# A change to a kernel

A Trainium2 kernel in raw Bass. Each change is traced through the code before it is run; then its result is given, and at the end why.

## The inputs

From the reference program:

~~~python
D_MODEL = 1024
BATCH = 1
SEQ = 512
DEPTH = 2
GRID_W = 64
CTX_LEN = 256
HEAD_DIM = 64
N_GROUPS = 4
GROUP_WIDTH = D_MODEL // N_GROUPS
MIX_WIDTH = N_GROUPS * GROUP_WIDTH
N_HEADS = GROUP_WIDTH // HEAD_DIM
N_KV_HEADS = N_HEADS // 2
KV_WIDTH = N_KV_HEADS * HEAD_DIM
WIN = 128
BLOCK = 128
NA_ROWS = 8
NA_COLS = 16
HGRN_CHUNK = 64
D_FF = 256 * ((8 * D_MODEL // 3 + 255) // 256)
CONV_W = 3
ROPE_BASE = 10000.0
ALPHA = (2 * DEPTH) ** 0.25
BETA = (8 * DEPTH) ** -0.25
EPS = 1e-6
IN_SPLIT = (GROUP_WIDTH, KV_WIDTH, KV_WIDTH,
            GROUP_WIDTH, KV_WIDTH, KV_WIDTH,
            GROUP_WIDTH, GROUP_WIDTH, GROUP_WIDTH, GROUP_WIDTH, GROUP_WIDTH,
            GROUP_WIDTH, GROUP_WIDTH, GROUP_WIDTH)
IN_WIDTH = sum(IN_SPLIT)
kernel_name = 'hybrid_parallel_groups_dit_block'
_drawn_inputs = setup_inputs
def setup_inputs(seed: int = 0) -> dict:
    key = jax.random.key(seed)
    ks = jax.random.split(key, 19)
    f32 = jnp.float32
    nrm = lambda k, shape, s: jax.random.normal(k, shape, f32) * s
    return {
        'x': nrm(ks[0], (BATCH, SEQ, D_MODEL), 1.0),
        'c': nrm(ks[1], (BATCH, D_MODEL), 1.0),
        'ctx': nrm(ks[2], (BATCH, CTX_LEN, D_MODEL), 1.0),
        'c_ctx': nrm(ks[3], (D_MODEL,), 1.0),
        'w_mod': nrm(ks[4], (DEPTH, D_MODEL, 6 * D_MODEL), 0.5 * D_MODEL ** -0.5),
        'b_mod': nrm(ks[5], (DEPTH, 6 * D_MODEL), 0.02),
        'w_in': nrm(ks[6], (DEPTH, D_MODEL, IN_WIDTH), D_MODEL ** -0.5),
        'w_out': nrm(ks[7], (DEPTH, MIX_WIDTH, D_MODEL), BETA * MIX_WIDTH ** -0.5),
        'ln_g': 1.0 + nrm(ks[8], (DEPTH, 2, D_MODEL), 0.02),
        'ln_b': nrm(ks[9], (DEPTH, 2, D_MODEL), 0.02),
        'attn_sink': nrm(ks[10], (DEPTH, N_HEADS), 1.0),
        'qk_norm': 1.0 + nrm(ks[11], (DEPTH, 2, HEAD_DIM), 0.02),
        'hgrn_lb_logits': nrm(ks[12], (2, DEPTH, GROUP_WIDTH), 1.0),
        'hgrn_onorm': 1.0 + nrm(ks[13], (DEPTH, GROUP_WIDTH), 0.02),
        'na_rpb': nrm(ks[14], (DEPTH, N_HEADS, 2 * NA_ROWS - 1, 2 * NA_COLS - 1), 0.1),
        'ffn_w_up': nrm(ks[15], (DEPTH, D_MODEL, 2 * D_FF), D_MODEL ** -0.5),
        'ffn_conv_w': nrm(ks[16], (DEPTH, CONV_W, 2 * D_FF), CONV_W ** -0.5),
        'ffn_conv_b': nrm(ks[17], (DEPTH, 2 * D_FF), 0.02),
        'ffn_w_down': nrm(ks[18], (DEPTH, D_FF, D_MODEL), BETA * D_FF ** -0.5),
    }
def setup_inputs(seed=0):
    import zlib
    import numpy as np
    out = dict(_drawn_inputs(seed))
    spreads = {}
    factors = {'ctx': 6.257,
     'c_ctx': 2.754,
     'b_mod': 5.721,
     'attn_sink': 64.0,
     'qk_norm': 8.0,
     'hgrn_lb_logits': 8.0,
     'hgrn_onorm': 47.695,
     'na_rpb': 64.0,
     'ffn_conv_b': 8.0}
    for name, (base, spread) in spreads.items():
        noise = np.random.default_rng([zlib.crc32(name.encode()), seed]).standard_normal(out[name].shape)
        drawn = base * np.exp(spread * noise) if base else spread * noise
        out[name] = jnp.asarray(drawn.astype(out[name].dtype))
    for name, factor in factors.items():
        out[name] = (out[name] * factor).astype(out[name].dtype)
    return out
~~~

## The kernel

This version passes the check below. Parts that the changes do not touch are left out, as marked.

~~~python
import concourse.bass as bass
from concourse import mybir
from contextlib import ExitStack
import math
D_MODEL, SEQ, CTX, DEPTH = 1024, 512, 256, 2
P = 128
KT = D_MODEL // P
TOK = SEQ + CTX
NLT, NCT = SEQ // P, CTX // P
NT = NLT + NCT
HEADS, HD = 4, 64
D_FF = 256 * ((8 * D_MODEL // 3 + 255) // 256)
FT = D_FF // P
# ... lines 14 to 16 left out
NEG = -1e30
LEVELS = 7
GRID_W, NA_ROWS, NA_COLS = 64, 8, 16
BIAS_ROWS = 2 * NA_ROWS - 2
SLOT = 2048
RING = 3
ACT_LEVELS = 2
KDN = 4
DN_GROUPS = -(-FT // KDN)
QA, KVA, QB, KVB, QC, IC, FCF, FCB, GC, QD, KD, VD = range(12)
FEATURE = (QC, FCF, FCB, QD, KD)
LATENT_ONLY = (QA, QB, QC, GC, QD)
MOD_FIRST = 8
def slot_parts(l, s):
    ctx = l + 1 < DEPTH or s not in LATENT_ONLY
# ... lines 32 to 55 stand in the diff
    m = units + 1 - first
# ... lines 57 to 69 stand in the diff
            u.append(("up", l, j, 0))
            for _ in range(mods_behind(j)):
# ... lines 72 to 77 left out
STREAM = list(dict.fromkeys(USES))
# ... lines 79 to 88 stand in the diff
        holder[place] = n
# ... lines 90 to 103 stand in the diff
    with stack:
        H = sb("H", NT * D_MODEL)
        X = sb("X", KT * TOK)
        U = sb("U", 21504)
        W = sb("W", 9984)
        WR = sb("WR", RING * SLOT)
# ... lines 110 to 116 left out
        XH = nc.alloc_sbuf_tensor_at("XH", [P, KT * TOK], f32r, offset=starts["X"])
        XL = nc.alloc_sbuf_tensor_at("XL", [P, KT * TOK], f32r, offset=starts["U"] + 4 * FT * TOK)
        EU = nc.alloc_sbuf_tensor_at("EU", [P, 21504], f32r, offset=starts["U"])
# ... lines 120 to 125 stand in the diff
        x3 = X[:, :].rearrange("p (k t) -> p k t", k=KT)
        xh3 = XH[:, :].rearrange("p (k t) -> p k t", k=KT)
        xl3 = XL[:, :].rearrange("p (k t) -> p k t", k=KT)
        whole = lambda e: (e[:, 0:2 * TOK], e[:, 2 * TOK:ENTRY])
# ... lines 130 to 162 left out
        pick = SC[:, 99:101]
# ... lines 164 to 170 stand in the diff
        rss = ST[:, 220:236]
# ... lines 172 to 192 left out
        lnp_of = lambda m: W[:, 1536:3584] if m % 2 else U[:, FT * TOK - 2048:FT * TOK]
# ... lines 194 to 202 left out
        nsink = ST[:, 236:244].rearrange("p (l h) -> p l h", l=DEPTH)
# ... lines 204 to 210 stand in the diff
        e_lb = sem("e_lb")
        halves = sem("halves")
        bias_in = sem("bias_in")
        ln_in = sem("ln_in")
# ... lines 215 to 223 left out
        tp_lat = sem("tp_lat")
# ... lines 225 to 230 stand in the diff
        xc_low = sem("xc_low")
        h_scaled = sem("h_scaled")
        h_ready = sem("h_ready")
        folded = sem("folded")
        x_lat = sem("x_lat")
        x_ctx = sem("x_ctx")
# ... lines 237 to 241 left out
        acts_low = sem("acts_low")
        rows_low = sem("rows_low")
        tile_used = sem("tile_used")
        job_sum = sem("job_sum")
        job_act = sem("job_act")
        roped = sem("roped")
        rot_tp = sem("rot_tp")
# ... lines 249 to 286 left out
        acc_sum = sem("acc_sum")
# ... lines 288 to 291 left out
        ln_done = sem("ln_done")
# ... lines 293 to 305 left out
        jobs = []
# ... lines 307 to 329 left out
        jobs_of = [[j for j in jobs if j.l == l] for l in range(DEPTH)]
        own_of = [[j for j in js if j.at is None] for js in jobs_of]
# ... lines 332 to 369 left out
        beside = {}
# ... lines 371 to 442 left out
        for key in STREAM:
# ... lines 444 to 468 left out
        ctx_before = [KT * sum(s[2] for s in stages[:m]) for m in range(5)]
        res = [(l, i) for l in range(DEPTH) for i in range(2)]
        tiles_before = [sum(tiles(l) for l, _ in res[:m]) for m in range(5)]
        def ga_before(m):
            return sum(4 if has_ctx(l) else 2 for l, _ in res[:m])
        def rope_end(l):
            return sum(j.rope for j in jobs if j.l <= l)
# ... lines 476 to 489 left out
        k_tiles = [[] for _ in res]
        n_q = n_used = 0
        for m, (l, i) in enumerate(res):
            total = FT if i else KT
            for n in range(2):
                single = KT - 4 if i == 0 else (FT - 2, FT - 6)[n]
                for k in range(total):
# ... lines 497 to 504 left out
                    q.key = ("down" if i else "out", l, n, k // KDN)
                    q.entry = entries[i][q.i % len(entries[i])]
# ... lines 507 to 517 stand in the diff
        def wait_all(eng, *pairs):
# ... lines 519 to 523 left out
        def unit_end(l):
            us = [u for u in units if u.l <= l]
            return len(us), sum(u.out for u in us), sum(u.state for u in us)
# ... lines 527 to 533 stand in the diff
            return bank(2 + n % 4)
        def lat_bank(m, k):
            return bank((0, 1, 6, 7)[k % 4] if m == 0 else (4 if m % 2 else 6) + k % 2)
        def ctx_bank(m, k):
            return bank((6, 6, 4)[m] + k % 2, 256)
        restored = [tiles(0), NLT, NLT]
        def restored_by(m):
            return sum(restored[:m])
# ... lines 542 to 547 left out
        def _(sp):
            for dst, src in ((PR[:, 0:1312], params), (CN[:, :], consts), (W[:, 0:2 * LEVELS * 64], masks)):
# ... lines 550 to 571 stand in the diff
                    rows = slice(32 * (k % 4), 32 * (k % 4) + 32)
                    mm = pe.matmul(mod_bank(n)[rows, 0:256], cond[:, k, :], wk[:, k, :],
# ... lines 574 to 587 left out
                mm.then_inc(mod_sum, 1)
# ... lines 589 to 595 stand in the diff
                    pe.wait_ge(xd_raw if k % 2 else x_raw, (k - 4) // 2 + 1)
                for t in range(NLT):
                    if m > 0 and k == 0:
                        pe.wait_ge(ln_done, tiles_before[m - 1] + t + 1)
# ... lines 600 to 606 stand in the diff
                    pe.wait_ge(freed, count + k - 1)
                if m > 0 and k == 0:
                    pe.wait_ge(ln_done, tiles_before[m])
                for t in range(NCT):
                    mm = pe.transpose(ctx_bank(m, k)[:, t * P:(t + 1) * P], h3[:, NLT + t, k * P:(k + 1) * P], ident)
                mm.then_inc(tp_ctx, 1)
# ... lines 613 to 622 left out
            def turn_all(m):
                for k in range(KT + 1):
                    if k < KT:
# ... lines 626 to 631 stand in the diff
                        n = MOD_FIRST + j.mac - 1
# ... lines 633 to 661 stand in the diff
                        pe.wait_ge(roped, q.r + 1)
# ... lines 663 to 913 left out
        def _(act):
# ... lines 915 to 923 left out
            def copy_mod(n):
# ... lines 925 to 927 left out
# ... lines 928 to 946 stand in the diff
                            act.wait_ge(x_val, KT * l + k + 1)
                            act.activation(xh3[:, k, 0:SEQ], xv[:, k % 2, :], ACT.Copy).then_inc(x_high, 1)
                        if with_ctx and k >= 1:
                            act.wait_ge(xc_val, k)
                            act.activation(xh3[:, k - 1, SEQ:TOK], xvc[:, (k - 1) % 2, :], ACT.Copy).then_inc(xc_high, 1)
            def take_projections(l, js):
# ... lines 953 to 959 stand in the diff
                        act.wait_ge(job_sum, j.sum)
                        ps3 = bank(j.bank).rearrange("p (i c) -> p i c", i=2)
                        if j.kind == "feat":
                            lo, hi = (0, SEQ) if j.b == 0 else (SEQ, TOK)
# ... lines 964 to 966 left out
                        elif j.rope:
# ... lines 968 to 970 left out
                            if j.r >= 3:
                                act.wait_ge(roped, j.r - 2)
                            ins = act.activation(raw[:, j.r % 3, :], bank(j.bank), ACT.Copy)
                        else:
# ... lines 975 to 980 stand in the diff
                        tb = bank(7)
                        cols = slice(q.a * 256, q.a * 256 + 256)
# ... lines 983 to 987 left out
            def hgrn(l):
                us = units_of[l]
                act.preload_act_table_set("natural_log_exp_and_others")
                for i in range(-3, len(us)):
# ... lines 992 to 995 left out
                    if 0 <= i + 2 < len(us):
# ... lines 997 to 1006 left out
                        if u.out:
# ... lines 1008 to 1015 left out
                            act.activation(E[:, 1:8, :], E[:, 1:8, :], ACT.Exp, scale=-1.0)
# ... lines 1017 to 1028 stand in the diff
                    for c in chunks_at[l, i]:
                        if c.eng != "act":
                            continue
                        act.wait_ge(p_tp, c.index + 1)
# ... lines 1033 to 1062 left out
            def gates(m):
                l, i = res[m]
                def take_gates(v):
                    for hf in range(2):
                        act.wait_ge(ga_sum, ga_before(m) + 2 * v + hf + 1)
                        act.activation(gav[:, v, hf * 512:(hf + 1) * 512], bank(2 + hf), ACT.Copy).then_inc(ga_in, 1)
                if i == 0:
                    wait_all(act, (o_norm, quads_end(l)), (pt_act, copies_end(l)[0]))
                    act.dma_start(lnp_of(m), ln_rows[m].partition_broadcast(P)).then_inc(ln_in, 16)
                else:
                    act.wait_ge(up_sum, 2 * FT * (l + 1))
                for q in k_tiles[m]:
# ... lines 1075 to 1080 stand in the diff
                        take_gates(1)
                    if q.k % KDN == 0:
                        act.wait_ge(w_arrived[PLAN[SLOT_AT[q.key]][0]], 16 * PLAN[SLOT_AT[q.key]][1])
# ... lines 1084 to 1094 left out
                for t in range(tiles(l)):
                    b = bnb[:, t, :]
                    if m < 3:
                        act.wait_ge(rstd_ready, tiles_before[m] + t + 1)
                        step(act.activation(b[:, 15:16], b[:, 12:13], ACT.Copy, scale=b[:, 14:15]))
# ... lines 1100 to 1105 stand in the diff
                    jg = FT * l + j
# ... lines 1107 to 1109 left out
                    act.activation(sl[jg % 2][:, 0:n], at[jg % 2][:, 0:n], ACT.Silu).then_inc(gate_ready, 1)
# ... lines 1111 to 1139 left out
        def _(dve):
# ... lines 1141 to 1170 left out
            step(dve.memset(sel[64:P, 1:2], 1.0))
# ... lines 1172 to 1178 stand in the diff
                for k in range(KT):
# ... lines 1180 to 1191 left out
            def mod_out(l, i, src):
# ... lines 1193 to 1195 left out
                if 4 <= i < 8 or 16 <= i < 20:
                    step(dve.tensor_tensor(o, s3, b, ALU.add))
                    dve.tensor_scalar(o, o, 1.0, None, ALU.add).then_inc(mod_done, 1)
                else:
# ... lines 1200 to 1209 stand in the diff
                shift = lambda k, v: mod3[:, l, j0 + k, v:v + 1]
                if m == 0:
                    dve.wait_ge(mod_done, MOD_FIRST)
# ... lines 1213 to 1227 stand in the diff
                        dve.wait_ge(tp_lat, KT * m + k + 1)
# ... lines 1229 to 1542 left out
            def residual(m):
# ... lines 1544 to 1559 left out
                for n in range(2):
                    low_parts(k_tiles[m][:ahead] if n == 0 else k_tiles[m][ahead:])
                    for t in range(nt):
                        job = n * nt + t
# ... lines 1564 to 1570 stand in the diff
                                fold_norm(m)
                            else:
                                dve.wait_ge(ln_in, 16 * (m + 1))
                        dve.wait_ge(acc_sum, 2 * tb + job + 1)
# ... lines 1575 to 1631 left out
        def _(pool):
# ... lines 1633 to 1639 left out
            def head_roots(js):
                for j in js:
                    if j.rope and j.slot in (QB, KVB):
# ... lines 1643 to 1647 left out
                        ins.then_inc(root_ready, 1)
# ... lines 1649 to 1657 stand in the diff
                        u = us[i + 3]
                        f = cz[u.d][:, u.b, u.t * P:(u.t + 1) * P]
                        y = YB[u.g % 2]
                        pool.wait_ge(e_in, 8 * l + 4 * u.d + (2 if u.t < NLT else 0) + u.b + 1)
# ... lines 1662 to 1669 left out
                    if 0 <= i + 1 < len(us):
# ... lines 1671 to 1682 left out
                        if u.out:
# ... lines 1684 to 1690 stand in the diff
                step(pool.tensor_scalar(ross[:, 0:n], ross[:, 0:n], 1.0 / HD, EPS, ALU.mult, ALU.add))
# ... lines 1692 to 1697 stand in the diff
# ... lines 1698 to 1712 left out
            def low_part(u):
                pool.wait_ge(w_high, u.c + 1)
# ... lines 1715 to 1729 stand in the diff
# ... lines 1730 to 1739 left out
                for j in range(FT):
# ... lines 1741 to 1746 left out
                    if j < restored[2 * l]:
                        restore(2 * l, j)
# ... lines 1749 to 1754 stand in the diff
# ... lines 1755 to 1773 left out
        late = (np.arange(P) % (2 * h)) >= h
# ... lines 1775 to 1777 left out
def kernel(x, c, ctx, c_ctx, w_mod, b_mod, w_in, w_out, ln_g, ln_b, attn_sink, qk_norm, hgrn_lb_logits,
# ... lines 1779 to 1782 left out
    A = np.asarray
# ... lines 1784 to 1787 left out
    weights = np.zeros((len(STREAM), P, SLOT), f)
    for n, (kind, l, i, g) in enumerate(STREAM):
        if kind == "up":
            w = w_up[l].reshape(KT, P, 2, FT, P)[:, :, :, i, :].transpose(1, 0, 2, 3)
        elif kind in ("mod", "in"):
# ... lines 1793 to 1806 left out
    params = np.concatenate([q.reshape(P, -1) for q in (
        cv, per(A(b_mod)), per(conv), lbl, every(A(qk_norm)), every(A(hgrn_onorm)), every(A(attn_sink)),
        np.stack([per(A(ln_g).reshape(2 * DEPTH, D_MODEL)), per(A(ln_b).reshape(2 * DEPTH, D_MODEL))], 2))], 1)
    rpb = A(na_rpb)
    bias = np.full((DEPTH, 2, GRID_W, HEADS, BIAS_ROWS, GRID_W), NEG, f)
# ... lines 1812 to 1816 left out
    bias = bias.reshape(DEPTH, P, HEADS, BIAS_ROWS * GRID_W)
    ln_rows = np.concatenate([A(ln_g), A(ln_b)], -1).reshape(2 * DEPTH, 2 * D_MODEL)
# ... lines 1819 to 1822 left out
# ... lines 1823 to 1828 stand in the diff
~~~

## The check

Each version is built for the chip and then run in the instruction-level simulator with its race detector on. The run must end, and the outputs must be finite and agree with the reference within bounds. A version can fail by a data race, a semaphore race, a deadlock, NaN or inf, wrong values, a read of memory that it has not written, or a refusal by the build. The simulator fills memory that was never written with NaN and refuses most reads of bytes that still belong to an earlier tile. The race detector takes semaphore waits and drains, with what follows from them, as order. Queue order serves between TensorE's matmuls and transposes, except in the row-tile case below; on another engine it does not order a compute instruction's write after an earlier compute instruction's read, whatever the distance. It also counts as data races, when nothing orders them, two engines on one PSUM bank and 32-partition quadrant, reads included; two matmuls from different row tiles of one tiling mode into one bank and quadrant; and two Pool instructions in which different Q7 cores both read or both write the same 16 partitions, the cores being counted from each operand's start partition. A wait on an engine's compute instruction covers its earlier compute instructions. Most reads of SBUF or PSUM bytes last written under another tensor's name are refused, padding included.

## Change 1, to the kernel above

~~~diff
--- before.py
+++ after.py
@@ -32,24 +32,21 @@
     if s in (FCF, FCB):
         return [("feat", b, w) for w in (1, 0) for b in range(2)]
     if s in FEATURE:
-        return [("feat", b, w) for b in range(2) for w in range(1 + ctx)]
+        return [("feat", b, w) for w in range(1 + ctx) for b in range(2)]
     return [("tok", p, 0) for p in range(2 + ctx)]
+ORDER = (QC, GC, IC, FCF, FCB, QA, KVA, QB, KVB, VD, QD, KD)
+PIECES = 4
 def mixer_jobs(l):
     whole = lambda s: [(("in", l, s, 0), p) for p in slot_parts(l, s)]
     gate = whole(FCF)
     own = whole(QC) + whole(GC) + whole(IC)
     extra = [(("mod", 0, i, 0), ("mod", i, 0)) for i in range(MOD_FIRST, 24)] if l == 0 else []
-    mixed, n = [], len(own)
-    for k, part in enumerate(own):
+    mixed, n = own[:1], len(own) - 1
+    for k, part in enumerate(own[1:]):
         mixed += [part] + extra[k * len(extra) // n:(k + 1) * len(extra) // n]
     mixed += gate[:2]
     back = whole(FCB)
-    turned = [p for s in (QA, KVA, QB, KVB) for p in whole(s)]
-    plain = [p for s in (QD, KD, VD) for p in whole(s)]
-    rest = turned[:3]
-    for k in range(len(turned) - 3):
-        rest += [plain[k], turned[k + 3]]
-    rest += plain[len(turned) - 3:]
+    rest = [p for s in ORDER[5:] for p in whole(s)]
     beside = {-2: gate[2:3], -1: gate[3:4], 0: back[:2], 1: back[2:3], 2: back[3:4]}
     units = 4 * NT
     first = 3
@@ -57,13 +54,36 @@
     for i in range(m):
         beside[first + i] = rest[i * len(rest) // m:(i + 1) * len(rest) // m]
     return mixed, beside
+def weight_splits(l):
+    own, beside = mixer_jobs(l)
+    first = {}
+    for i in sorted(beside):
+        for key, _ in beside[i]:
+            first.setdefault(ORDER.index(key[2]), i)
+    behind, late = {}, {}
+    starts = [n for n, (key, _) in enumerate(own) if key[0] == "in"]
+    for at in range(4):
+        opening = [n for n in starts if own[n][0][2] == ORDER[at]][0] + (at == 0)
+        behind[opening] = at + 1
+    for at in range(5, len(ORDER)):
+        begin = first[at - 1] + (ORDER[at] == QD)
+        for q in range(PIECES):
+            late.setdefault(begin + q // 2, []).append((at, q))
+    return behind, late
 def mods_behind(j):
     return 0 if j == 0 else 2 if j < 4 else 1
 def uses():
     u = [("mod", 0, i, 0) for i in range(MOD_FIRST)]
     for l in range(DEPTH):
         own, beside = mixer_jobs(l)
-        u += [key for key, _ in own] + [key for i in sorted(beside) for key, _ in beside[i]]
+        behind, late = weight_splits(l)
+        for n, (key, _) in enumerate(own):
+            u.append(key)
+            if n in behind:
+                u.append(("in", l, ORDER[behind[n]], 0))
+        for i in range(-2, 4 * NT + 1):
+            u += [("in", l, ORDER[at], 0) for at, _ in late.get(i, [])]
+            u += [key for key, _ in beside[i]]
         u += [("out", l, n, g) for n in range(2) for g in range(KT // KDN)]
         nxt = list(range(24)) if l + 1 < DEPTH else []
         for j in range(FT):
@@ -79,10 +99,12 @@
 SLOT_AT = {key: n for n, key in enumerate(STREAM)}
 def ring_plan():
     final = {key: n for n, key in enumerate(USES)}
-    holder, count, plan = [None] * RING, [0] * RING, []
+    places = RING + 1
+    holder, count, plan = [None] * places, [0] * places, []
     for n, key in enumerate(STREAM):
         kind, l = key[:2]
-        free = range(1 if kind in ("up", "down") or (kind == "mod" and l > 0) else 0, RING)
+        inner = kind in ("up", "down") or l > 0 and (kind == "mod" or key == ("in", l, QC, 0))
+        free = range(1 if inner else 0, places if kind == "mod" and l == 0 else RING)
         place = min(free, key=lambda p: -1 if holder[p] is None else final[STREAM[holder[p]]])
         count[place] += 1
         plan.append((place, count[place], holder[place]))
@@ -90,14 +112,14 @@
     return plan
 PLAN = ring_plan()
 ENTRY = 2 * TOK + 2 * 512
-def hybrid_backbone(nc, weights, x, ctx_in, consts, masks, params, bias_d, ln_rows, out):
+def hybrid_backbone(nc, weights, x, ctx_in, consts, masks, params, bias_d, ln_rows, kept, out):
     f32, u8 = mybir.dt.float32, mybir.dt.uint8
     f32r = mybir.dt.float32r
     ALU, ACT, AX = mybir.AluOpType, mybir.ActivationFunctionType, mybir.AxisListType.X
     stack = ExitStack()
     starts = {}
     def sb(name, cols, dt=f32):
-        starts[name] = nc.sbuf_base
+        starts[name] = -(-nc.sbuf_base // 32) * 32
         return stack.enter_context(nc.sbuf_tensor(name, [P, cols], dt))
     def sem(name):
         return stack.enter_context(nc.semaphore(name))
@@ -120,6 +142,8 @@
         EV = nc.alloc_sbuf_tensor_at("EV", [P, 2 * TOK], f32r, offset=starts["W"] + 4 * 1536)
         EW = nc.alloc_sbuf_tensor_at("EW", [P, 2 * ENTRY], f32r, offset=starts["W"] + 4 * 6656)
         WS = nc.alloc_sbuf_tensor_at("WS", [P, 2 * SLOT], f32r, offset=starts["W"] + 4 * 7680)
+        HL = nc.alloc_sbuf_tensor_at("HL", [P, NT * D_MODEL], f32r, offset=starts["H"])
+        WL = nc.alloc_sbuf_tensor_at("WL", [P, RING * SLOT], f32r, offset=starts["WR"])
         def bank(n, cols=512):
             return PS[n // 2][:, (n % 2) * 512:(n % 2) * 512 + cols]
         h3 = H[:, :].rearrange("p (t d) -> p t d", t=NT)
@@ -164,7 +188,28 @@
         zcol = SC[:, 101:102]
         mhalf = SC[:, 64:64 + 32]
         mod3 = MOD[:, :].rearrange("p (l j v) -> p l j v", l=DEPTH, j=48)
-        ring = WR[:, :].rearrange("p (r c) -> p r c", r=RING)
+        xlat = HL[:, 0:KT * SEQ].rearrange("p (k t) -> p k t", k=KT)
+        xctx = HL[:, KT * SEQ:].rearrange("p (k t) -> p k t", k=KT)
+        vlat = U[:, 7680:7680 + KT * SEQ].rearrange("p (k t) -> p k t", k=KT)
+        vctx = U[:, 11776:11776 + KT * CTX].rearrange("p (k t) -> p k t", k=KT)
+        lnp_mixer = x3[:, :, SEQ:TOK]
+        places = [WR[:, r * SLOT:(r + 1) * SLOT] for r in range(RING)] + [U[:, 17920:17920 + SLOT]]
+        pair = lambda e, at: e[:, at:at + 512].rearrange("p (c n) -> p c n", c=2)
+        def high_piece(l, at, q):
+            if l > 0 and at == 0:
+                return pair(EU, 3072 + 512 * q)
+            if ORDER[at] == QD:
+                return pair(EU, 17408 + 512 * q)
+            if ORDER[at] == KD:
+                if q == 3:
+                    return EU[:, 10496:10496 + 2 * 3840].rearrange("p (c n) -> p c n", c=2)[:, :, 0:256]
+                return pair(EU, (19456, 9984, 13824)[q])
+            if at % 2:
+                return pair(EU, 15360 + 512 * q)
+            return pair(EU, (19968, 20480, 20992, 17408)[q])
+        def raw_piece(t, l, at, q):
+            place = PLAN[SLOT_AT["in", l, ORDER[at], 0]][0]
+            return pair(t, place * SLOT + 512 * q)
         raw = U[:, 18432:19968].rearrange("p (r c) -> p r c", r=3)
         rot = [U[:, 9984:10496], U[:, 13824:14336]]
         rb = [U[:, 10496:10752], U[:, 14336:14592]]
@@ -204,7 +249,7 @@
         at = [W[:, 1536 + i * 768:1536 + (i + 1) * 768] for i in range(2)]
         vt = [W[:, 3072 + i * 768:3072 + (i + 1) * 768] for i in range(2)]
         sl = [W[:, 4608 + i * 768:4608 + (i + 1) * 768] for i in range(2)]
-        w_arrived = [sem(f"w_arrived{r}") for r in range(RING)]
+        w_arrived = [sem(f"w_arrived{r}") for r in range(RING + 1)]
         consts_in = sem("consts_in")
         h_in = sem("h_in")
         sc_ready = sem("sc_ready")
@@ -225,6 +270,13 @@
         tp_ctx = sem("tp_ctx")
         x_raw = sem("x_raw")
         xd_raw = sem("xd_raw")
+        p_val = sem("p_val")
+        pc_val = sem("pc_val")
+        xl_pool = sem("xl_pool")
+        xl_dve = sem("xl_dve")
+        in_high = sem("in_high")
+        in_low = sem("in_low")
+        h_kept = sem("h_kept")
         x_val = sem("x_val")
         xc_val = sem("xc_val")
         xc_high = sem("xc_high")
@@ -507,11 +559,21 @@
                     q.before = k_tiles[m][q.i - len(entries[i])].done if q.i >= len(entries[i]) else None
                     release[q.key] = (rows_low, q.q + 1)
                     k_tiles[m].append(q)
+        splits = [weight_splits(l) for l in range(DEPTH)]
+        first_job, last_sum = {}, {}
+        for j in jobs:
+            if j.kind != "mod":
+                j.order = ORDER.index(j.slot)
+                first_job.setdefault((j.l, j.order), j)
+                last_sum[j.l, j.order] = j.sum
+        def pieces_to(l, at, q):
+            return PIECES * (len(ORDER) * l + at) + q + 1
+        POOL_K = 3
         def split_parts(q, nt):
             a, r = q.entry
             return (a[:, 0:nt * P], a[:, TOK:TOK + nt * P]), (r[:, 0:512], r[:, 512:])
         def rows_of(q):
-            return ring[:, PLAN[SLOT_AT[q.key]][0], (q.k % KDN) * 512:(q.k % KDN) * 512 + 512]
+            return places[PLAN[SLOT_AT[q.key]][0]][:, (q.k % KDN) * 512:(q.k % KDN) * 512 + 512]
         def before_up(l):
             n = max(n for n in range(SLOT_AT["up", l, 0, 0]) if PLAN[n][0] == 0)
             return release[STREAM[n]]
@@ -527,7 +589,7 @@
         def mods_done(l):
             return 24 * (l + 1)
         def half_slot(u):
-            return ring[:, PLAN[SLOT_AT[u.key]][0], :].rearrange("p (k h c) -> p k h c", k=KT, h=2)[:, :, u.half, :]
+            return places[PLAN[SLOT_AT[u.key]][0]].rearrange("p (k h c) -> p k h c", k=KT, h=2)[:, :, u.half, :]
         def maps_of(u, hh):
             return bank(2 + 2 * (u.g % 2) + hh)[:, 0:LEVELS * 64]
         def mod_bank(n):
@@ -550,22 +612,22 @@
                 sp.dma_start(dst, src).then_inc(consts_in, 16)
             sp.dma_start(h3[:, 0:NLT, :], x.rearrange("(t p) d -> p t d", p=P)).then_inc(h_in, 16)
             for n, key in enumerate(STREAM):
-                if n == 4:
-                    sp.dma_start(h3[:, NLT:NT, :], ctx_in.rearrange("(t p) d -> p t d", p=P)).then_inc(h_in, 16)
                 place, count, before = PLAN[n]
                 if before is not None:
                     sp.wait_ge(*release[STREAM[before]])
+                if n == 4:
+                    sp.dma_start(h3[:, NLT:NT, :], ctx_in.rearrange("(t p) d -> p t d", p=P)).then_inc(h_in, 16)
                 if place == 0 and key[1] > 0 and STREAM[before][1] < key[1]:
                     sp.wait_ge(acc_sum, 2 * tiles_before[2 * key[1]])
                 half = key[0] == "down" and key[3] == DN_GROUPS - 1 and FT % KDN
                 cols = (FT % KDN) * 512 if half else SLOT
-                sp.dma_start(ring[:, place, 0:cols], weights[n, :, 0:cols]).then_inc(w_arrived[place], 16)
+                sp.dma_start(places[place][:, 0:cols], weights[n, :, 0:cols]).then_inc(w_arrived[place], 16)
         @block.tensor
         def _(pe):
             def slot(key):
                 place, count, _ = PLAN[SLOT_AT[key]]
                 pe.wait_ge(w_arrived[place], 16 * count)
-                return ring[:, place, :]
+                return places[place]
             def mod_products(n, key):
                 wk = slot(key).rearrange("p (k c) -> p k c", k=KT)
                 for k in range(KT):
@@ -589,7 +651,7 @@
             pe.wait_ge(consts_in, 48)
             pe.wait_ge(cond_ready, 1)
             def turn_latent(m, k):
-                freed, count = (None, (x_val, 0), (x_lat, KT), (x_val, KT))[m] or (None, 0)
+                freed, count = (None, (x_val, 0), (p_val, KT), (x_val, KT))[m] or (None, 0)
                 if m > 0 and k >= 2:
                     pe.wait_ge(freed, count + k - 1)
                 if m == 0 and k >= 4:
@@ -600,7 +662,7 @@
                     mm = pe.transpose(lat_bank(m, k)[:, t * P:(t + 1) * P], h3[:, t, k * P:(k + 1) * P], ident)
                 mm.then_inc(tp_lat, 1)
             def turn_context(m, k):
-                freed, count = ((x_ctx, 0), (xc_val, 0), (x_ctx, KT))[m]
+                freed, count = ((pc_val, 0), (xc_val, 0), (pc_val, KT))[m]
                 if m == 0 and k == 0:
                     pe.wait_ge(h_in, 32)
                 if k >= 2:
@@ -626,6 +688,45 @@
                         turn_latent(m, k)
                     if k >= 1:
                         turn_context(m, k - 1)
+            def job_product(j, i, k, wl, xl, start, stop):
+                half = k % 2
+                w = (raw_piece(WL, j.l, j.order, k // 2) if wl else high_piece(j.l, j.order, k // 2))[:, half, :]
+                if j.kind == "feat":
+                    lat = (xlat[:, k, :] if xl else xh3[:, k, 0:SEQ])
+                    con = (xctx[:, k, :] if xl else xh3[:, k, SEQ:TOK])
+                    acts = con if j.b else lat
+                    return pe.matmul(bank(j.bank, CTX if j.b else SEQ), w[:, j.a * P:(j.a + 1) * P], acts, start=start, stop=stop)
+                t = 2 * j.a + i
+                if xl:
+                    acts = xlat[:, k, t * P:(t + 1) * P] if t < NLT else xctx[:, k, (t - NLT) * P:(t - NLT + 1) * P]
+                else:
+                    acts = xh3[:, k, t * P:(t + 1) * P]
+                return pe.matmul(bank(j.bank)[:, i * 256:(i + 1) * 256], acts, w, start=start, stop=stop)
+            def opening(l, js):
+                for j in js:
+                    for k in range(KT):
+                        if j is js[0]:
+                            pe.wait_ge(x_lat, KT * l + k + 1)
+                            if k % 2 == 0:
+                                pe.wait_ge(in_high, pieces_to(l, 0, k // 2))
+                        job_product(j, 0, k, False, False, start=(k == 0), stop=False)
+                for j in js:
+                    for k in range(KT):
+                        if j is js[0] and k % 2 == 0:
+                            pe.wait_ge(in_low, pieces_to(l, 0, k // 2))
+                        job_product(j, 0, k, True, False, start=False, stop=False)
+                for j in js:
+                    for k in range(KT):
+                        if j is js[0]:
+                            if k < POOL_K:
+                                pe.wait_ge(xl_pool, 2 * POOL_K * l + k + 1)
+                            else:
+                                pe.wait_ge(xl_dve, 2 * (KT - POOL_K) * l + k - POOL_K + 1)
+                        mm = job_product(j, 0, k, False, True, start=False, stop=(k == KT - 1))
+                    mm.then_inc(job_sum, 1)
+                if l == 0:
+                    for k in range(KT):
+                        turn_context(0, k)
             def projections(l, js):
                 for j in js:
                     if j.kind == "mod":
@@ -633,29 +734,22 @@
                         pe.wait_ge(mod_done, n - 3)
                         mod_products(n, j.key)
                         continue
-                    wk = slot(j.key).rearrange("p (k c) -> p k c", k=KT)
+                    if j is jobs_of[l][0]:
+                        opening(l, js[:2])
+                        continue
+                    if j is jobs_of[l][1]:
+                        continue
                     if j.freed:
                         pe.wait_ge(job_act, j.freed)
-                    opening = j is jobs_of[l][0]
-                    if not opening:
-                        pe.wait_ge(x_ctx, KT * (l + 1))
-                    if j.kind == "feat":
-                        lo, hi = (0, SEQ) if j.b == 0 else (SEQ, TOK)
+                    pe.wait_ge(in_low, pieces_to(l, j.order, PIECES - 1))
+                    pe.wait_ge(x_ctx, KT * (l + 1))
+                    pe.wait_ge(xl_pool, 2 * POOL_K * (l + 1))
+                    pe.wait_ge(xl_dve, 2 * (KT - POOL_K) * (l + 1))
+                    for i in range(2 if j.kind == "tok" else 1):
                         for k in range(KT):
-                            if opening:
-                                pe.wait_ge(x_lat, KT * l + k + 1)
-                            mm = pe.matmul(bank(j.bank)[:, 0:hi - lo], wk[:, k, j.a * P:(j.a + 1) * P],
-                                           x3[:, k, lo:hi], start=(k == 0), stop=(k == KT - 1))
-                    else:
-                        for i in range(2):
-                            t = 2 * j.a + i
-                            for k in range(KT):
-                                mm = pe.matmul(bank(j.bank)[:, i * 256:(i + 1) * 256], x3[:, k, t * P:(t + 1) * P],
-                                               wk[:, k, :], start=(k == 0), stop=(k == KT - 1))
+                            for n, (wl, xl) in enumerate(((False, False), (True, False), (False, True))):
+                                mm = job_product(j, i, k, wl, xl, start=(k == 0 and n == 0), stop=(k == KT - 1 and n == 2))
                     mm.then_inc(job_sum, 1)
-                    if opening and l == 0:
-                        for k in range(KT):
-                            turn_context(0, k)
                     for n in j.mods:
                         mod_columns(n)
                     for q in j.turns:
@@ -928,19 +1022,38 @@
                 act.activation(modrow[:, n % 4, :], mod_bank(n)[:, 0:256], ACT.Copy).then_inc(mod_copied, 1)
             for k in range(0, KT, 2):
                 act.wait_ge(tp_lat, k + 1)
-                act.activation(x3[:, k, 0:SEQ], lat_bank(0, k), ACT.Copy).then_inc(x_raw, 1)
+                act.activation(vlat[:, k, :], lat_bank(0, k), ACT.Copy).then_inc(x_raw, 1)
             for i in range(MOD_FIRST):
                 copy_mod(i)
+            def high_weights(l, at, q):
+                place, count, _ = PLAN[SLOT_AT["in", l, ORDER[at], 0]]
+                if q == 0:
+                    act.wait_ge(w_arrived[place], 16 * count)
+                    if at >= 2:
+                        act.wait_ge(job_sum, last_sum[l, at - 2])
+                    elif l > 0 and at == 1:
+                        act.wait_ge(acc_sum, 2 * tiles_before[2 * l])
+                    if ORDER[at] in (QD, KD):
+                        act.wait_ge(roped, rope_end(l))
+                    if ORDER[at] == KD:
+                        act.wait_ge(rot_tp, rope_end(l))
+                act.activation(high_piece(l, at, q), raw_piece(WR, l, at, q), ACT.Copy).then_inc(in_high, 1)
+            def high_context(l, k):
+                act.wait_ge(pc_val, KT * l + k + 1)
+                act.activation(xh3[:, k, SEQ:TOK], vctx[:, k, :], ACT.Copy).then_inc(x_ctx, 1)
             def modulate(m):
                 l, j0, with_ctx = stages[m]
-                if m == 0:
-                    return
-                elif m == 2:
-                    act.wait_ge(folded, m)
-                    for k in range(KT):
-                        act.wait_ge(tp_lat, KT * m + k + 1)
-                        act.activation(x3[:, k, 0:SEQ], lat_bank(m, k), ACT.Identity, bias=mod3[:, l, j0 + k, 0:1],
-                                       scale=mod3[:, l, j0 + 8 + k, 0:1]).then_inc(x_lat, 1)
+                if m % 2 == 0:
+                    if l > 0:
+                        act.wait_ge(acts_low, k_tiles[m - 1][-1].q + 1)
+                    for k in range(KT + 1):
+                        if k < KT:
+                            if k % 2 == 0:
+                                high_weights(l, 0, k // 2)
+                            act.wait_ge(p_val, KT * l + k + 1)
+                            act.activation(xh3[:, k, 0:SEQ], vlat[:, k, :], ACT.Copy).then_inc(x_lat, 1)
+                        if l > 0 and k >= 1:
+                            high_context(l, k - 1)
                 else:
                     for k in range(KT + 1):
                         if k < KT:
@@ -953,7 +1066,7 @@
                 dest = {QC: lambda a: cq[:, a, :], FCF: lambda a: cz[0][:, a, :], FCB: lambda a: cz[1][:, a, :],
                         QD: lambda a: qT["D"][:, a, :], KD: lambda a: kT["D"][:, a, :]}
                 tok_dest = {IC: ci, GC: cg, VD: vv["D"]}
-                for j in js:
+                for n_j, j in enumerate(js):
                     if j.kind == "mod":
                         copy_mod(MOD_FIRST + j.mac - 1)
                     else:
@@ -975,6 +1088,13 @@
                             ins = act.activation(tok_dest[j.slot][:, 2 * j.a:2 * j.a + 2, :], ps3,
                                                  ACT.Silu if j.slot == GC else ACT.Copy)
                         ins.then_inc(job_act, 1)
+                    if js is own_of[l]:
+                        if l == 0 and n_j == 1:
+                            for k in range(KT):
+                                high_context(l, k)
+                        if n_j in splits[l][0]:
+                            for q in range(PIECES):
+                                high_weights(l, splits[l][0][n_j], q)
                     for q in j.turns:
                         act.wait_ge(rot_tp, q.r + 1)
                         grp = "A" if q.slot in (QA, KVA) else "B"
@@ -1017,12 +1137,21 @@
                         act.activation(DEC[:, u.g % 4:u.g % 4 + 1], cb[:, last:last + 1], ACT.Exp)
                         act.activation(E[:, 8, :], cb, ACT.Exp, bias=cb[:, last:last + 1], scale=-1.0).then_inc(expd, 1)
                     take_projections(l, beside.get((l, i - 1), []))
+                    for at, q in splits[l][1].get(i, []):
+                        high_weights(l, at, q)
                 for i in (len(us) - 1, len(us)):
                     take_projections(l, beside[l, i])
                 act.wait_ge(o_out, unit_end(l)[1])
                 act.wait_ge(s_new, unit_end(l)[2])
                 act.wait_ge(atd, unit_end(l)[1])
                 act.dma_start(biasv, bias_d[l]).then_inc(bias_in, 16)
+                if l == 0:
+                    act.dma_start(h3[:, 0:NLT, :], x.rearrange("(t p) d -> p t d", p=P)).then_inc(h_in, 16)
+                    act.dma_start(h3[:, NLT:NT, :], ctx_in.rearrange("(t p) d -> p t d", p=P)).then_inc(h_in, 16)
+                else:
+                    act.wait_ge(h_kept, 16 * NLT)
+                    act.dma_start(h3[:, 0:NLT, :], kept.rearrange("(t p) d -> p t d", p=P)).then_inc(h_in, 16)
+                    act.dma_start(lnp_mixer, ln_rows[2 * l - 1].rearrange("(k c) -> k c", k=KT).partition_broadcast(P)).then_inc(ln_in, 16)
             def attention(l):
                 au = atts_of[l]
                 for i in range(len(au) + 2):
@@ -1075,6 +1204,7 @@
                     if q.i == 2:
                         if i == 1:
                             act.wait_ge(hid_ready, FT * (l + 1))
+                        if m == 3:
                             act.dma_start(lnp_of(m), ln_rows[m].partition_broadcast(P)).then_inc(ln_in, 16)
                         take_gates(0)
                     if q.i == 4 and has_ctx(l):
@@ -1100,6 +1230,9 @@
                         step(act.activation(b[:, 15:16], b[:, 15:16], ACT.Copy, scale=-1.0))
                         act.activation(h3[:, t, :], h3[:, t, :], ACT.Identity, bias=b[:, 15:16],
                                        scale=b[:, 14:15]).then_inc(ln_done, 1)
+                        if m == 1 and t < NLT:
+                            act.wait_ge(ln_done, tiles_before[m] + t + 1)
+                            act.dma_start(kept[t * P:(t + 1) * P, :], h3[:, t, :]).then_inc(h_kept, 16)
             def ffn(l):
                 n = TOK if has_ctx(l) else SEQ
                 def gate(j):
@@ -1172,7 +1305,7 @@
             dve.memset(mhalf, -0.5).then_inc(halves, 1)
             def mod_macs(key, mac):
                 place, count, _ = PLAN[SLOT_AT[key]]
-                wk = ring[:, place, :].rearrange("p (k c) -> p k c", k=KT)
+                wk = places[place].rearrange("p (k c) -> p k c", k=KT)
                 if mac >= 3:
                     dve.wait_ge(mod_sum, MOD_FIRST + mac - 2)
                 dve.wait_ge(w_arrived[place], 16 * count)
@@ -1200,10 +1333,24 @@
                     dve.tensor_tensor(o, s3, b, ALU.add).then_inc(mod_done, 1)
             for k in range(1, KT, 2):
                 dve.wait_ge(tp_lat, k + 1)
-                dve.tensor_copy(x3[:, k, 0:SEQ], lat_bank(0, k)).then_inc(xd_raw, 1)
+                dve.tensor_copy(vlat[:, k, :], lat_bank(0, k)).then_inc(xd_raw, 1)
             for i in range(MOD_FIRST):
                 dve.wait_ge(mod_sum, i + 1)
                 mod_out(0, i, mod_bank(i)[:, 256:260])
+            def low_acts(l, con):
+                if con:
+                    dve.wait_ge(tp_ctx, ctx_before[2 * l] + KT)
+                else:
+                    dve.wait_ge(tp_lat, KT * (2 * l + 1))
+                    if l > 0:
+                        dve.wait_ge(h_kept, 16 * NLT)
+                for k in range(POOL_K, KT):
+                    dve.wait_ge(x_ctx if con else x_lat, KT * l + k + 1)
+                    if con:
+                        ins = dve.tensor_tensor(xctx[:, k, :], vctx[:, k, :], xh3[:, k, SEQ:TOK], ALU.subtract)
+                    else:
+                        ins = dve.tensor_tensor(xlat[:, k, :], vlat[:, k, :], xh3[:, k, 0:SEQ], ALU.subtract)
+                    ins.then_inc(xl_dve, 1)
             def modulate(m):
                 l, j0, with_ctx = stages[m]
                 scale = lambda k, v: mod3[:, l, j0 + 8 + k, v:v + 1]
@@ -1213,15 +1360,24 @@
                     dve.wait_ge(x_raw, KT // 2)
                     dve.wait_ge(xd_raw, KT // 2)
                     for k in range(KT):
-                        t = x3[:, k, 0:SEQ]
-                        dve.tensor_scalar(t, t, scale(k, 0), shift(k, 0), ALU.mult, ALU.add).then_inc(x_lat, 1)
+                        t = vlat[:, k, :]
+                        dve.tensor_scalar(t, t, scale(k, 0), shift(k, 0), ALU.mult, ALU.add).then_inc(p_val, 1)
+                    low_acts(l, 0)
                 else:
                     dve.wait_ge(folded, m)
                 if m % 2 == 0:
-                    for k in range(KT):
-                        dve.wait_ge(tp_ctx, ctx_before[m] + k + 1)
-                        dve.tensor_scalar(x3[:, k, SEQ:TOK], ctx_bank(m, k), scale(k, 1), shift(k, 1), ALU.mult,
-                                          ALU.add).then_inc(x_ctx, 1)
+                    for k in range(KT + 1):
+                        if m > 0 and k < KT:
+                            dve.wait_ge(tp_lat, KT * m + k + 1)
+                            dve.tensor_scalar(vlat[:, k, :], lat_bank(m, k), scale(k, 0), shift(k, 0), ALU.mult,
+                                              ALU.add).then_inc(p_val, 1)
+                        if k >= 1:
+                            dve.wait_ge(tp_ctx, ctx_before[m] + k)
+                            dve.tensor_scalar(vctx[:, k - 1, :], ctx_bank(m, k - 1), scale(k - 1, 1), shift(k - 1, 1), ALU.mult,
+                                              ALU.add).then_inc(pc_val, 1)
+                    if m > 0:
+                        low_acts(l, 0)
+                    low_acts(l, 1)
                     return
                 for k in range(KT + 1):
                     if k < KT:
@@ -1564,7 +1720,7 @@
                         if job == 0:
                             dve.wait_ge(ga_in, ga_before(m + 1))
                             if m == 0:
-                                dve.wait_ge(h_in, 32)
+                                dve.wait_ge(h_in, 64)
                             else:
                                 dve.wait_ge(h_ready, restored_by(m))
                             if m < 3:
@@ -1649,9 +1805,13 @@
                         roots[0] += 1
             def hgrn(l):
                 us = units_of[l]
-                if l > 0:
-                    for t in range(restored[2 * l - 1]):
-                        restore(2 * l - 1, t)
+                for q in range(PIECES):
+                    low_weights(l, 0, q)
+                low_acts(l, 0)
+                low_acts(l, 1)
+                for n in sorted(splits[l][0]):
+                    for q in range(PIECES):
+                        low_weights(l, splits[l][0][n], q)
                 pool.wait_ge(mod_done, mods_done(l))
                 for i in range(-3, len(us)):
                     if 0 <= i + 3 < len(us):
@@ -1684,7 +1844,10 @@
                             pool.tensor_tensor(QK[u.g % 4], cq[:, u.b, u.t * P:(u.t + 1) * P], KB[u.g % 4], ALU.mult)
                         pool.tensor_tensor(KE[u.g % 2][:, lo:8, :], EX[u.g % 2][:, 1 + lo:9, :],
                                            KB[u.g % 4].unsqueeze(1).broadcast_to([P, 8 - lo, P]), ALU.mult).then_inc(ke, 1)
+                    for at, q in splits[l][1].get(i - 1, []):
+                        low_weights(l, at, q)
                     head_roots(beside.get((l, i - 1), []))
+                assert max(splits[l][1]) < len(us) - 1
                 head_roots(beside[l, len(us) - 1])
                 n = 2 * tiles(l) * 2
                 pool.wait_ge(ro_sq, 2 * (l + 1))
@@ -1692,6 +1855,24 @@
                 for c in range(0, n, n // 4):
                     ins = pool.tensor_tensor(ross[:, c:c + n // 4], ross[:, c:c + n // 4], mhalf[:, 0:n // 4], ALU.pow)
                 ins.then_inc(ro_rstd, 1)
+            def low_weights(l, at, q):
+                pool.wait_ge(in_high, pieces_to(l, at, q))
+                pool.tensor_tensor(raw_piece(WL, l, at, q), raw_piece(WR, l, at, q), high_piece(l, at, q),
+                                   ALU.subtract).then_inc(in_low, 1)
+            def low_acts(l, con):
+                if con:
+                    pool.wait_ge(tp_ctx, ctx_before[2 * l] + KT)
+                else:
+                    pool.wait_ge(tp_lat, KT * (2 * l + 1))
+                    if l > 0:
+                        pool.wait_ge(h_kept, 16 * NLT)
+                for k in range(POOL_K):
+                    pool.wait_ge(x_ctx if con else x_lat, KT * l + k + 1)
+                    if con:
+                        ins = pool.tensor_tensor(xctx[:, k, :], vctx[:, k, :], xh3[:, k, SEQ:TOK], ALU.subtract)
+                    else:
+                        ins = pool.tensor_tensor(xlat[:, k, :], vlat[:, k, :], xh3[:, k, 0:SEQ], ALU.subtract)
+                    ins.then_inc(xl_pool, 1)
             def scale_bias(l):
                 pool.wait_ge(bias_in, 16 * (l + 1))
                 pool.tensor_scalar(U[:, 0:HEADS * BIAS_ROWS * 64], U[:, 0:HEADS * BIAS_ROWS * 64], 1.0 / SCALE, None,
@@ -1715,15 +1896,23 @@
                 pool.tensor_tensor(ws5[:, u.c % 2, 1], half_slot(u), ws5[:, u.c % 2, 0],
                                    ALU.subtract).then_inc(w_low, 1)
             def restore(m, t):
-                lnp = lnp_of(m)
                 if t == 0:
                     pool.wait_ge(ln_in, 16 * (m + 1))
-                    pool.wait_ge(tp_lat, KT * (m + 2))
-                    if m < 2:
-                        pool.wait_ge(tp_ctx, ctx_before[m + 2])
-                pool.tensor_tensor(h3[:, t, :], h3[:, t, :], lnp[:, 0:1024], ALU.mult).then_inc(h_scaled, 1)
+                    if m == 1:
+                        pool.wait_ge(h_in, 80)
+                    else:
+                        pool.wait_ge(tp_lat, KT * (m + 2))
+                        if m < 2:
+                            pool.wait_ge(tp_ctx, ctx_before[m + 2])
+                if m == 1:
+                    row = h3[:, t, :].rearrange("p (k c) -> p k c", c=CTX)
+                    gain, offset = lnp_mixer[:, 0:4, :], lnp_mixer[:, 4:8, :]
+                else:
+                    row = h3[:, t, :]
+                    gain, offset = lnp_of(m)[:, 0:1024], lnp_of(m)[:, 1024:2048]
+                pool.tensor_tensor(row, row, gain, ALU.mult).then_inc(h_scaled, 1)
                 pool.wait_ge(h_scaled, restored_by(m) + t + 1)
-                pool.tensor_tensor(h3[:, t, :], h3[:, t, :], lnp[:, 1024:2048], ALU.add).then_inc(h_ready, 1)
+                pool.tensor_tensor(row, row, offset, ALU.add).then_inc(h_ready, 1)
             def gated(l):
                 n = TOK if has_ctx(l) else SEQ
                 m = 2 * l + 1
@@ -1749,6 +1938,9 @@
             for l in range(DEPTH):
                 hgrn(l)
                 scale_bias(l)
+                if l > 0:
+                    for t in range(restored[2 * l - 1]):
+                        restore(2 * l - 1, t)
                 layer_norm(2 * l)
                 gated(l)
                 layer_norm(2 * l + 1)
@@ -1823,6 +2015,7 @@
     aps = [nc.dram_tensor(f"in_{k}", v.shape, mybir.dt.from_np(v.dtype), kind="ExternalInput").ap()
            for k, v in arrays.items()]
     out = nc.dram_tensor("out_h", (SEQ, D_MODEL), mybir.dt.float32, kind="ExternalOutput").ap()
-    hybrid_backbone(nc, *aps, out)
+    kept = nc.dram_tensor("kept", (SEQ, D_MODEL), mybir.dt.float32, kind="Internal").ap()
+    hybrid_backbone(nc, *aps, kept, out)
     r = run_bass_kernel_spmd(nc, [{f"in_{k}": v for k, v in arrays.items()}], core_ids=[0])
     return r.results[0]["out_h"].reshape(1, SEQ, D_MODEL)
~~~

### Trace

1. The hunks in order.
- `slot_parts`, `mixer_jobs`, `ORDER`: latent halves come first, no mods between jobs 0 and 1, `rest` follows `ORDER`.
- `weight_splits`, `uses`: place weight loads ahead of their jobs.
- `ring_plan`: a fourth place, for layer 0 mods only. QC of layer 1 avoids place 0.
- Names: `kept` (DRAM), `HL` over H, `WL` over WR, `vlat`/`vctx` in U, `lnp_mixer` in X, high pieces in EU.
- Semaphores `p_val`, `pc_val`, `xl_pool`, `xl_dve`, `in_high`, `in_low`, `h_kept`.
- SP: the context load moves behind the release wait.
- PE: three-product projections and a two-job opening.
- ACT: `high_weights`, `high_context`, reloads of H, and the `ln_in` load for m=1 moved into `hgrn(1)`.
- DVE and Pool: `low_acts`, `low_weights`; `restore(1)` moved after `scale_bias(1)`.

2. Job order. QC at l=0 gives (0,0),(1,0),(0,1),(1,1) as (half, ctx). `mixed = own[:1]` followed by `own[1]` keeps `jobs_of[l][1]` the second QC job, so `opening(l, js[:2])` gets both latent halves. At l=1 QC has just those two. `job_sum` rises 1, 2 in order.

3. Does the opening lose `j.freed`? It does not wait `job_act`. At l=1 its first product waits `x_lat` 9, which ACT raises after all its layer 0 job copies in its stream, and those copies are what free job banks. At l=0 `x_lat` 1 follows `p_val` 1, and DVE raises that after `x_raw` 4 and `xd_raw` 4, so banks 0, 1, 6 and 7 have been read. Closed for those readers; the job bank numbers are left out.

4. Can the opening stall? ACT puts QC's four pieces out with `x_lat`. Pool runs `low_weights(0,0,q)`, then k=0..2 of `low_acts`, and DVE takes k=3..7. PE's waits top out at `xl_pool` 3 and `xl_dve` 5 at l=0. PE then turns the context, DVE raises `pc_val`, and ACT runs `high_context` after job 1. At l=1 the base is 6 and 10, matching two passes of 3 and of 5. The cycle is open.

5. Late pieces. At l=0 `rest` has 15+8=23 jobs over m = 24+1-3 = 22 steps, about one a step. QA (at=5) begins at `first[4]`=0, pieces at 0 and 1, its job at 3. QD begins one past VD's first job; VD has three jobs, so QD's pieces precede its job. Twelve slots of four pieces per layer match `pieces_to`: 48 is the base at l=1. The wait of KD on `rot_tp` depends on `turns`, left out.

6. Do the high pieces collide with place 3? Place 3 is U 17920..19967. Even slots use 19968..21503 and 17408..17919; odd slots use 15360..17407. They are disjoint. QD uses 17408..19455, over `raw`, behind `roped` at `rope_end(l)`. KD overlays `rot` and `rb` behind `roped` and `rot_tp`. In layer 1, QC uses EU 3072..5119 behind `acts_low`, and ACT has by then passed every `rstd_ready` of m=1.

7. Names. `low_weights` writes WL and PE reads WL; the next load rewrites WR. `low_acts` writes HL and PE reads `xlat`/`xctx`. H is afterwards loaded again, under H: from x and ctx at l=0, and four tiles from `kept` at l=1. Every latent tile that residual(2) needs is rewritten. The ACT loads follow `take_projections` of the last jobs, whose `job_sum` waits show PE's reads finished. All operands of Pool subtracts lie in SBUF, so none breaks the bar on PSUM.

8. `kept`. Four stores add 16 each to `h_kept`; every wait is for 64, the total. `low_acts(1,0)` on both engines waits 64 before HL overwrites H, and the reload waits 64 before reading DRAM. Each store follows an ACT wait on `ln_done` for its tile. Closed.

9. `h_in`. Latent 16, context 32, reload 64, kept 80. Is the value 16 ambiguous with the context load? With four places, n=4 is the first load with a holder, so placing the load behind `pe`'s release keeps it after the latent wait. The two reloads at l=0 are only waited for as 64 together; the kept load follows much later work. These counts hold.

10. `ln_in`. Increments: m=0 in `gates(0)` (16), m=1 in `hgrn(1)` (32), m=2 in `gates(2)` (48), m=3 in `gates(3)` (64). `restore(1,0)` on Pool waits `ln_in` 32. Can the m=2 increment meet that wait? Previously `restore(1, t)` stood at the start of Pool's `hgrn(1)`, so all of layer 1's mixer put Pool's wait before the m=2 load. Now Pool does `hgrn(1)`, `scale_bias(1)`, then the restore, while ACT does `hgrn(1)`, `attention(1)`, then `act.dma_start(lnp_of(m), ...)` in `gates(2)`.

11. What orders ACT's m=2 load after Pool's wait for 32? Its guards are `o_norm` at `quads_end(1)` and `pt_act`. Pool's printed order has nothing for attention after `scale_bias`, so what attention takes from Pool (scaled bias, `ro_rstd`) precedes the restore. `h_ready` 10 is waited for by DVE in residual(2), which ACT's load does not await. ACT never waits for `ln_in` itself. So neither Pool's wait nor the m=1 load's completion is before the m=2 load.

12. Does the shared ACT queue order them? The Trainium skill's DMA page says completion is not FIFO per issuing engine and that two DMAs in flight on one semaphore can fill each other's count. So 16 from m=0 plus increments from m=2 can meet the wait for 32 while `lnp_mixer` has not landed. The producer of `o_norm` is left out; a dependence there on Pool's restore could close this.

13. The other pairs on `ln_in`. The m=1 load follows `hid_ready` 22, after Pool's restore(0). The m=3 load follows `hid_ready` 44, after restore(2). Only the m=1/m=2 pair lost its order.

14. X as home of `lnp_mixer`: 8×256=2048 columns, gain in k 0..3, offset in k 4..7, rows viewed as 4×256. Layer 1's attention writes only columns 0..511 of each k, so the values survive. No value fault appears.

15. Weighing. Deadlock is possible only through left-out turn and root lines, and no value fault was found. The one concrete finding is the wait for `ln_in` 32, which two unordered loads can satisfy since the restore moved behind `scale_bias`. The detector judges by order rather than by distance, so the forecast is a semaphore race; a hidden dependence through `o_norm` is the main way it would pass.

Verdict before the run: it fails with a semaphore race (chance of passing: 42 in 100).

### Result

The version failed with a semaphore race.

~~~text
SemaphoreRace: Activation (I-16073) increments semaphore 110:ln_in from 32 to 48 and is not ordered after Pool (I-22973)'s wait for it >= 32, which can be met by Activation (I-15798) (incremented it to 32) and also by this update: on hardware the wait may pass after either.
~~~

## Trying a fix

Steps 10 to 12 already find this fault. I-15798 is the m=1 load (`ln_in` 16 to 32) in `hgrn(1)`, I-16073 the m=2 load (32 to 48) in `gates(2)`, and I-22973 Pool's wait in `restore(1, 0)`. ACT must wait for 32 before the later load.

~~~diff
--- before.py
+++ after.py
@@ -1198,4 +1198,6 @@
                 if i == 0:
                     wait_all(act, (o_norm, quads_end(l)), (pt_act, copies_end(l)[0]))
+                    if m > 0:
+                        act.wait_ge(ln_in, 16 * m)
                     act.dma_start(lnp_of(m), ln_rows[m].partition_broadcast(P)).then_inc(ln_in, 16)
                 else:
~~~

For m=2 the new wait asks for 32, the sum of the m=0 and m=1 loads. The m=2 increment then follows the increments that Pool's wait counted, so it cannot stand in for the m=1 load. No cycle arises: both awaited loads are issued earlier on ACT and need nothing after this wait. The m=3 load remains behind `hid_ready`. The main risk is another fault in the large change that this report hid. Chance of passing: 72 in 100.

The patched version passed the check.

The run confirms that ordering the m=2 load behind the counted increments is enough; nothing was run on a chip. It cures the fault; the price is that ACT holds that load, and what follows it on ACT, until the m=1 load has landed. "ACT must wait for 32" is too strong: a wait for an `h_ready` that Pool raises after its own wait would also order the load.

## Why change 1 failed

An increment that a wait did not count is safe when it is ordered after that wait, or after the increments that the wait counted; the check's message gives only the first way. Before the change, `restore(2 * l - 1, t)` opened Pool's `hgrn(1)`, ahead of what ACT needs from Pool in that mixer. On a chip, harm needs the m=1 load still unfinished after attention, which the printed lines neither show nor exclude.

The trace in hindsight. The forecast was right, and steps 10 to 12 decided it.

Step 11 rested on left-out attention lines, and step 12 left open what raises `o_norm`; the result settles that neither supplies the missing order. Step 9 rested on the left-out latent wait of `h_in`, and step 5 left the `rot_tp` wait of KD to unprinted `turns`. The patched version passes with those lines unchanged, so under the check they hold.

To carry over. When a wait on a semaphore shared by successive DMA loads moves later in its engine's program, check that the next load is still issued, by a direct wait or through other engines, either after that wait or after the full count of the earlier loads; sharing a DMA queue with the earlier load orders neither.
